# A change to a kernel

A Trainium2 kernel in Tile. Each change is traced through the code before it is run; then its result is given, and at the end why.

## The inputs

From the reference program:

~~~python
D_MODEL = 1024
BATCH = 1
SEQ = 256
DEPTH = 2
CHUNK = 64
D_A = 512
CONV_A_WIDTH = 31
D_B = 512
POOL_WINDOWS = (2, 4, 8, 16)
POOL_GROUPS = len(POOL_WINDOWS)
POOL_GROUP_DIM = D_B // POOL_GROUPS
D_MIX_EVEN = D_A + D_B
IN_EVEN = 2 * D_A + D_B
D_C = 512
CONV_C_WIDTH = 3
D_D = 512
SGU_BLOCK = 128
SGU_HEADS = 4
SGU_HEAD_DIM = D_D // SGU_HEADS
D_MIX_ODD = D_C + D_D
IN_ODD = 3 * D_C + 2 * D_D
D_FF_DENSE = 2816
N_EXPERTS = 8
TOP_K = 2
D_FF_EXPERT = 3584
ALPHA = (2 * DEPTH) ** 0.25
BETA = (8 * DEPTH) ** -0.25
LN_EPS = 1e-5
N_EVEN = (DEPTH + 1) // 2
N_ODD = DEPTH // 2
kernel_name = "hybrid_conv_pool_shortconv_sgu_moe_deepnorm"
~~~

The reference program's inputs, by name, type and shape:

~~~text
x: float32 [1, 256, 1024]
even_w_in: float32 [1, 1024, 1536]
even_conv_a_w: float32 [1, 31, 512]
even_conv_a_b: float32 [1, 512]
even_norm_a_g: float32 [1, 512]
even_norm_a_b: float32 [1, 512]
even_pool_w: float32 [1, 4, 128, 128]
even_pool_scale: float32 [1, 512]
even_w_out: float32 [1, 1024, 1024]
even_ln1_g: float32 [1, 1024]
even_ln1_b: float32 [1, 1024]
even_ffn_w_gate: float32 [1, 1024, 2816]
even_ffn_w_up: float32 [1, 1024, 2816]
even_ffn_w_down: float32 [1, 2816, 1024]
even_ln2_g: float32 [1, 1024]
even_ln2_b: float32 [1, 1024]
odd_w_in: float32 [1, 1024, 2560]
odd_conv_c_w: float32 [1, 3, 512]
odd_sgu_norm_g: float32 [1, 512]
odd_sgu_norm_b: float32 [1, 512]
odd_sgu_w: float32 [1, 4, 128, 128]
odd_sgu_b: float32 [1, 4, 128]
odd_w_out: float32 [1, 1024, 1024]
odd_ln1_g: float32 [1, 1024]
odd_ln1_b: float32 [1, 1024]
odd_router: float32 [1, 1024, 8]
odd_moe_w_gate: float32 [1, 8, 1024, 3584]
odd_moe_w_up: float32 [1, 8, 1024, 3584]
odd_moe_w_down: float32 [1, 8, 3584, 1024]
odd_ln2_g: float32 [1, 1024]
odd_ln2_b: float32 [1, 1024]
~~~

## The kernel

This version passes the check below. Parts that the changes do not touch are left out, as marked.

~~~python
from collections import deque
from contextlib import ExitStack
import concourse.bass as bass
import concourse.tile as tile
from concourse import mybir
from concourse._compat import with_exitstack
F32 = mybir.dt.float32
F32R = mybir.dt.float32r
I32 = mybir.dt.int32
U32 = mybir.dt.uint32
AF = mybir.ActivationFunctionType
OP = mybir.AluOpType
AX = mybir.AxisListType
PSUM = bass.MemoryType.PSUM
P = 128
T = 256
D = 1024
DB = D // P
FF = 2816
FE = 3584
# ... lines 21 to 23 left out
WIN_TAPS = 31
E_TAPS = 6
LNS = ("even_ln1", "even_ln2", "odd_ln1")
RSQRT_SEED = 0x5F3759DF
HI_BUFS, LO_BUFS = 6, 5
LOOK_HI, LOOK_LO = 4, 3
# ... lines 30 to 42 stand in the diff
HOLD_EARLY, HOLD_FF = 1, 9
CUT_FF, CUT_GATE = 3, 6
FIRST_CUT = 1
WARM = (6, 0, 0)
FAST1, HI1, LO1 = True, 5, 4
# ... lines 48 to 54 stand in the diff
    def __getitem__(self, at):
        p, k, f = at
        if isinstance(k, int):
            return self.tiles[k // 4][p, k % 4, f]
        q = k.start // 4
        return self.tiles[q][p, k.start - 4 * q:k.stop - 4 * q, f]
@with_exitstack
def tile_trunk(ctx: ExitStack, tc: tile.TileContext, a: dict, out: bass.AP, caps=CAPS, starts=STARTS,
               stop=None, dump=None):
    nc = tc.nc
    te, ve, se, pe_, sy = nc.tensor, nc.vector, nc.scalar, nc.gpsimd, nc.sync
    ctx.enter_context(tc.manual_schedule())
    consts = ctx.enter_context(tc.tile_pool(name="consts", bufs=1))
    rawp = ctx.enter_context(tc.tile_pool(name="rawp", bufs=RAW_BUFS))
    hip = ctx.enter_context(tc.tile_pool(name="hip", bufs=HI_BUFS))
    lop = ctx.enter_context(tc.tile_pool(name="lop", bufs=LO_BUFS))
    tok = ctx.enter_context(tc.tile_pool(name="tok", bufs=1))
    small = ctx.enter_context(tc.tile_pool(name="small", bufs=4))
    early = ExitStack()
    fx = ctx.enter_context(tc.tile_pool(name="fx", bufs=1, side="right"))
    big = early.enter_context(tc.tile_pool(name="big", bufs=1))
    lnp = early.enter_context(tc.tile_pool(name="lnp", bufs=1))
    psum = ctx.enter_context(tc.tile_pool(name="psum", bufs=4, space=PSUM))
    def bank(tag="mm"):
        return psum.tile([P, 512], F32, name=tag, tag=tag)
    def mm(o, lhsT, rhs, start, stop):
        te.matmul(o, lhsT, rhs, start=start, stop=stop)
# ... lines 82 to 84 left out
    def cols_chunk(w, c0):
        chunks.append((lambda: w[:, c0:c0 + 256].rearrange("(k p) f -> p k f", p=P), DB, 256))
    def rows_chunk(w, r0):
        chunks.append((lambda: w[r0:r0 + 256, :].rearrange("(k p) f -> p k f", p=P), 2, D))
    def block_chunk(w, r0, c0):
        chunks.append((lambda: w[r0:r0 + 512, c0:c0 + 512].rearrange("(k p) f -> p k f", p=P), 4, 512))
    def raw_half(n):
        c, h = divmod(n, 2)
        src, k, f = chunks[c]
        if c in ahead and ahead[c] in ("whi", "wlo"):
            if c not in raws:
                pool = hip if ahead[c] == "whi" else lop
                raws[c] = [pool.tile([P, k // 2, f], F32, name=ahead[c]) for _ in range(2)]
                for i, r in enumerate(raws[c]):
                    sy.dma_start(r, src()[:, i * k // 2:(i + 1) * k // 2, :])
            return raws[c][h]
        if c not in raws:
            tag = ahead.get(c, "raw")
            raws[c] = slot_pools[tag[:2]].tile([P, k, f], F32, name="raw", tag=tag)
# ... lines 104 to 107 left out
            elif c < len(chunks) - LAST_CUT:
# ... lines 109 to 112 left out
        return raws[c][:, :, h * P:(h + 1) * P] if k == DB else raws[c][:, h * k // 2:(h + 1) * k // 2, :]
# ... lines 114 to 116 left out
    def prep(hi_to, lo_to):
        hi_to, lo_to = (min(v, 2 * len(chunks) - 1) for v in (hi_to, lo_to))
        while made["hi"] <= hi_to:
# ... lines 120 to 122 left out
            if n not in his and n not in plain:
                his[n] = hip.tile(list(r.shape), F32R, name="whi")
                se.activation(his[n], r, AF.Copy)
        while made["lo"] <= lo_to:
            n = made["lo"]
            made["lo"] += 1
            if n not in los and n not in plain:
                r = raw_half(n)
                los[n] = lop.tile(list(r.shape), F32R, name="wlo")
                ve.tensor_tensor(los[n], r, his[n].bitcast(F32), op=OP.subtract)
    def spare_half():
        if not spare:
            two = rawp.tile([P, 2, D], F32R, name="held", tag="raw")
            spare.extend((two[:, 0, :], two[:, 1, :]))
        return spare.pop(0)
    def hold(n):
        r = raw_half(n)
        for d in (his, los):
            if n not in d:
                d[n] = spare_half().rearrange("p (k f) -> p k f", k=r.shape[1])
                if d is his:
                    se.activation(his[n], r, AF.Copy)
# ... lines 145 to 161 left out
    fg, fu, fd = a["even_ffn_w_gate"][0], a["even_ffn_w_up"][0], a["even_ffn_w_down"][0]
    o_in, o_out = a["odd_w_in"][0], a["odd_w_out"][0]
    mg, mu, md = a["odd_moe_w_gate"][0], a["odd_moe_w_up"][0], a["odd_moe_w_down"][0]
# ... lines 165 to 174 left out
    for i in range(NFP):
        cols_chunk(fg, i * 256)
        cols_chunk(fu, i * 256)
        if 0 < i < NFP - 1:
            rows_chunk(fd, (i - 1) * 256)
    for i in (NFP - 2, NFP - 1):
        rows_chunk(fd, i * 256)
    n_odd = 2 * len(chunks)
    for r0 in (0, 512):
        block_chunk(o_in, r0, 2048)
    for c0 in (1536, 1792, 1024, 1280, 512, 768, 0, 256):
        cols_chunk(o_in, c0)
# ... lines 187 to 193 stand in the diff
        if c in IN_HI + IN_LO:
            continue
        tag = min((v[0], t) for t, v in held_by.items() if t == "raw" or AHEAD[t][0] <= c < AHEAD[t][1])[1]
        held_by[tag] = held_by[tag][1:] + [c]
        if tag != "raw":
            ahead[n_moe // 2 + c] = tag
    passes = [[(p, n - n0) for p, n0 in starts if 0 <= n - n0 < NFB] for n in range(max(n0 for _, n0 in starts) + NFB)]
    plan = []
    for n, g in enumerate(passes):
        gate = [("g", p, f) for p, f in g]
        up = [("u", p, f) for p, f in g]
        dn = [("d", p, f) for p, f in passes[n - 1]] if n else []
        plan += gate + (dn + up if len(g) > 1 else up + dn)
    plan += [("d", p, f) for p, f in passes[-1]]
    last = starts[-1][0]
    spills, kept = {}, []
    for p, n0 in starts:
        kept = [(m, k) for m, k in kept if m + NFB > n0]
        spills[p] = []
        for _, n in _blocks(caps[p]):
            k = 2 if n == P else 1
            spills[p].append(sum(v for _, v in kept) + k > 4)
            if not spills[p][-1]:
                kept.append((n0, k))
    if len(passes[-1]) == 1 and caps[last] < P:
        plan.insert(len(plan) - 2, plan.pop(len(plan) - 5))
    def expert(p, w, r0, nr, c0, ncol):
        def src():
            if p and p not in eid_reg:
                eid_reg[p] = sy.value_load(ctli[0:1, p:p + 1], min_val=0, max_val=NE - 1)
            if p == 0:
                v = w[0, r0:r0 + nr, c0:c0 + ncol]
            else:
                v = w[bass.ds(eid_reg[p], 1), r0:r0 + nr, c0:c0 + ncol].rearrange("o r f -> (o r) f")
# ... lines 228 to 240 stand in the diff
    def stay_warm(n, w, m=None):
        m = w[:, 0:512] if m is None else m
        b = bank("acc") if n else None
        for _ in range(n):
            mm(b[:, :m.shape[1]], w[:, 0:P], m, True, True)
    ev = ctx.enter_context(ExitStack())
    evp = ev.enter_context(tc.tile_pool(name="evp", bufs=1))
# ... lines 248 to 255 left out
    X = tok.tile([P, 2, D], F32, name="tok")
# ... lines 257 to 277 left out
    def vec(n, j):
        i = 4 * names.index(n) + j
        return vecs[:, i:i + 1]
    def load_vecs():
        b = bank()
        te.transpose(b[:, 0:28], vrow, ident[:28, :28])
        te.transpose(b[:, 128:252], crow, ident[:124, :124])
        se.activation(vecs, b[:, 0:28], AF.Copy)
        se.activation(convw, b[:, 128:252], AF.Copy)
    def load_gains():
        b = bank("acc")
        te.transpose(b[:, 0:48], lrow, ident[:48, :48])
        se.activation(lnv, b[:, 0:48], AF.Copy)
    def split_T(src, dst, t):
        for q in range(2):
            b = bank()
# ... lines 294 to 296 left out
            split(dst[:, 4 * q:4 * q + 4, t * P:(t + 1) * P], dst[:, 4 * q:4 * q + 4, T + t * P:T + (t + 1) * P],
                  b3)
    def gained_T(dst, t, q, ln):
        bs = [bank("acc" if t else "mm") for _ in range(2)]
        for k in range(4):
            c = 4 * q + k
            o = bs[k // 2][:, k % 2 * P:(k % 2 + 1) * P]
            if t in quick:
                mm(o, X[:, t, c * P:(c + 1) * P], quick[t][0], True, True)
            else:
                te.transpose(o, X[:, t, c * P:(c + 1) * P], ident)
        for k in range(4):
            c = 4 * q + k
            o = bs[k // 2][:, k % 2 * P:(k % 2 + 1) * P]
            g, b = (lnv[:, 16 * LNS.index(ln) + i + c:][:, :1] for i in (0, 8))
# ... lines 312 to 315 left out
    def turn_split(dst, ln):
        cs = {}
        def turn(t, q, part):
            h = dst[:, 4 * q:4 * q + 4, t * P:(t + 1) * P]
            if part == 0:
                cs[t, q] = evac[0][:, 512 * q:512 * (q + 1)].rearrange("p (k f) -> p k f", k=4)
                gained_T(cs[t, q], t, q, ln)
                se.activation(h, cs[t, q], AF.Copy)
# ... lines 324 to 327 left out
    def ws_tile(w, xT, b=None, t=None):
        wh, wl = w
        if b is None:
            b = bank()
        o, ol = b, b[:, :T]
        if t is not None:
            o = ol = b.rearrange("p (s u f) -> p s u f", s=2, u=2)[:, :, t, :]
        for k in range(DB):
            x_, xl = xT[:, k, :], xT[:, k, :T]
            if t is not None:
                x_ = xl = x_.rearrange("p (s u f) -> p s u f", s=2, u=2)[:, :, t, :]
            if k < DB - 1:
                mm(o, wh[:, k, :], x_, k == 0, False)
                mm(ol, wl[:, k, :], xl, False, False)
            else:
                mm(ol, wl[:, k, :], xl, False, False)
                mm(o, wh[:, k, :], x_, False, True)
        return b
    evac = []
    def combine(b, o=None):
        c = evac[0][:, 1024 + T * (evac[1] % 2):][:, 0:T]
        se.activation(c, b[:, T:], AF.Copy)
        if o is None:
            o = evac[0][:, T * (evac[1] % 4):][:, 0:T]
        evac[1] += 1
        ve.tensor_tensor(o, b[:, :T], c, op=OP.add)
        return o
    def wm(o, lh, ll, wh, wl, start, stop):
        mm(o, lh, wh, start, False)
        mm(o, ll, wh, False, False)
        mm(o, lh, wl, False, stop)
    def split(dst_hi, dst_lo, y, scale=None):
        if scale is None:
            se.activation(dst_hi, y, AF.Copy)
            ve.tensor_tensor(dst_lo, y, dst_hi.bitcast(F32), op=OP.subtract)
        else:
            se.activation(dst_hi, y, AF.Copy, scale=scale)
            ve.scalar_tensor_tensor(dst_lo, y, scale, dst_hi.bitcast(F32), op0=OP.mult, op1=OP.subtract)
    def rstd_of(v):
        n = v.shape[1]
        def new(name):
            return small.tile([P, n], F32, name=f"{name}{n}", bufs=4 if n == 1 else 2)
        def times(y, h):
            u = new("ln_u")
# ... lines 372 to 377 left out
        e, y = new("ln_v"), new("ln_y")
        ve.tensor_scalar(e, v, EPS, None, op0=OP.add)
        ve.tensor_scalar(y.bitcast(I32), e.bitcast(I32), -0.5, float(RSQRT_SEED), op0=OP.mult, op1=OP.add)
        h = [new("ln_h") for _ in range(2)]
        for a_, f in zip(h, (-0.5, -1.6875)):
            ve.tensor_scalar(a_, e, f, None, op0=OP.mult)
        u, t, z, r = times(y, h[0]), new("ln_t"), new("ln_z"), new("ln_y")
        ve.scalar_tensor_tensor(t, u, 5.0 / 3.0, u, op0=OP.add, op1=OP.mult)
        ve.scalar_tensor_tensor(z, t, 1.25, y, op0=OP.add, op1=OP.mult)
# ... lines 387 to 393 stand in the diff
        return slice(h * 512, (h + 1) * 512)
    def stats(parts):
        st = small.tile([P, len(parts), 6], F32, name="ln_st")
        for i, s in enumerate(parts):
            ve.bn_stats(st[:, i, :], s)
        return aggregate(st)
    def residual(xres, acc, t, h, st):
        s = slice(h * 512, (h + 1) * 512)
        ve.scalar_tensor_tensor(xres[:, t, s], xres[:, t, s], ALPHA, acc, op0=OP.mult, op1=OP.add)
        ve.bn_stats(st[:, h, :], xres[:, t, s])
    quick = {}
    def unit(t, st, fast):
# ... lines 406 to 412 stand in the diff
                s = slice(h * 512, (h + 1) * 512)
                se.activation(r[:, s], r[:, s], AF.Identity, bias=off)
            rs = rstd_of(mv[:, 1:2])
            diag = lnp.tile([P, P], F32, name="rstds", bufs=2)
            ve.tensor_scalar(diag, ident, rs, None, op0=OP.mult)
            quick[t] = diag, rs
            return
        rs = rstd_of(mv[:, 1:2])
        ve.tensor_scalar(off, mv[:, 0:1], rs, -1.0, op0=OP.mult, op1=OP.mult)
        for h in range(2):
            s = slice(h * 512, (h + 1) * 512)
            se.activation(r[:, s], r[:, s], AF.Identity, scale=rs, bias=off)
    def level(t):
        if t in quick:
            for h in range(2):
                r = X[:, t, half(h)]
                se.activation(r, r, AF.Copy, scale=quick[t][1])
    def affine(gb, t, h):
        r = X[:, t, half(h)]
        ve.tensor_tensor(r, r, gb[0][:, half(h)], op=OP.mult)
        ve.tensor_tensor(r, r, gb[1][:, half(h)], op=OP.add)
    def gains(which, rows):
        for i, w in enumerate(("_g", "_b")):
            pe_.dma_start(rows[:, i, :], bcast(a[which + w][0], D))
        return rows[:, 0, :], rows[:, 1, :]
    def residual_ln(acc, lhs, ws, which, turn, nxt, more, last=False):
        sts = [small.tile([P, 2, 6], F32, name="ln_st") for _ in range(2)]
        left = [[(h, i) for h in range(2) for i in range(len(ws))] for _ in range(2)]
        if which == "even_ln1":
            left[0].sort(key=lambda o: (o[1] > 1, o[1] if o[1] < 2 else 0))
        def rows(t, upto):
            while left[t] and len(left[t]) > 2 * len(ws) - upto:
                h, i = left[t].pop(0)
                s = half(h)
                lh, ll = lhs(i, t)
                wm(acc[t][h], lh, ll, ws[i][0][:, 0, s], ws[i][1][:, 0, s], False, i == len(ws) - 1)
        rows(0, 8)
        rows(1, 8 if last else TURN_AT[0])
        for h in range(2):
            residual(X, acc[0][h], 0, h, sts[0])
        unit(0, sts[0], not last)
        residual(X, acc[1][0], 1, 0, sts[1])
        if last:
            residual(X, acc[1][1], 1, 1, sts[1])
        turn(0, 0, 0)
        rows(1, TURN_AT[1])
        turn(0, 1, 0)
        rows(1, 8)
        turn(0, 0, 1)
        if not last:
            residual(X, acc[1][1], 1, 1, sts[1])
        turn(0, 1, 1)
        at = state["use"]
        prep(state["use"] + (more if last or not FAST1 else HI1), made["lo"] - 1)
        unit(1, sts[1], FAST1 and not last)
        prep(state["use"] + more, state["use"] + (0 if last else more - 1 if not FAST1 else LO1))
        if last:
            stay_warm(WAIT[0], ws[-1][0][:, 0, :])
        nxt(0, 0)
        if last:
# ... lines 473 to 476 left out
        if not last:
            prep(at + more, at + more - 1)
# ... lines 479 to 485 left out
    def out_proj(yT, hook=None, plain_y=None):
        acc = [[bank("acc") for _ in range(2)] for _ in range(2)]
        ks = (4, 5, 6, 7, 0, 1, 2, 3)
# ... lines 489 to 555 left out
        for _ in range(min(n, len(bg))):
# ... lines 557 to 559 left out
    held = [fx.tile([P, n, P], F32, name="diag", tag=tag) for n, tag in ((16, "ft"), (4 * E_TAPS - 16, "fd"))]
# ... lines 561 to 583 left out
    for pair in range(2):
# ... lines 585 to 599 left out
    bs = [bank("acc") for _ in range(2)]
# ... lines 601 to 618 left out
    bs = [bank("acc") for _ in range(2)]
# ... lines 620 to 626 left out
    bs = [bank("acc") for _ in range(2)]
# ... lines 628 to 639 left out
    def conv_norm(i):
# ... lines 641 to 644 left out
        bs = []
# ... lines 646 to 649 left out
        mv = small.tile([P, 2, 2], F32, name="ln_mv2", bufs=1)
# ... lines 651 to 708 left out
        ve.tensor_tensor(s, s, sg, op=OP.mult)
# ... lines 710 to 719 left out
    acc, lhs, ws = out_proj(yT, hook, yb if PLAIN_Y else None)
    ev.close()
    fe = ctx.enter_context(tc.tile_pool(name="fe", bufs=1, side="right"))
    evac.append(fe.tile([P, 2048], F32, name="evac", tag="fe"))
# ... lines 724 to 732 left out
    acc = [[bank("acc") for _ in range(2)] for _ in range(2)]
# ... lines 734 to 751 left out
    fy = ctx.enter_context(tc.tile_pool(name="fy", bufs=1, side="right"))
    slot_pools.update(ra=rawp, f0=fx, f1=fx, fd=fx, ft=fx, fe=fe, fa=fy, fb=fy, fc=fy)
    fa = fy.tile([P, 2, 1024], F32, name="fa")
    fb = fy.tile([P, 2 * 1024 + 4], F32, name="fb")
    fc = fy.tile([P, 4, 512], F32, name="fc")
# ... lines 757 to 779 left out
    def gate_norm(t):
        mv = stats([vd[:, t, :]])
# ... lines 782 to 796 left out
    for pair in range(2):
# ... lines 798 to 804 left out
    for pair in range(2):
# ... lines 806 to 813 left out
        ve.tensor_tensor(s, b, sbs, op=OP.add)
# ... lines 815 to 820 left out
    for pair in range(2):
# ... lines 822 to 832 left out
    for pair in range(2):
# ... lines 834 to 856 left out
    slots = {}
    for n in sorted({n0 for c in caps for _, n0 in _blocks(c)}):
# ... lines 859 to 861 left out
        slots[n] = t_
    def cst(shape, name, dt=F32):
        return consts.tile(shape, dt, name=name)
    m8, idx, idf = cst([P, 2, NE], "m8"), cst([P, 2, NE], "idx", U32), cst([P, 2, NE], "idf")
    xrT = []
    def logits_T(t, q, part):
        if part == 0:
            if not xrT:
                two = big.tile([P, 2, DB, P], F32, name="xrt", tag="big")
                xrT.extend(two[:, i] for i in range(2))
            gained_T(xrT[t][:, 4 * q:4 * q + 4, :], t, q, "odd_ln1")
    def logits(t, part):
        if part:
            return
        b = bank()
        for k in range(DB):
            mm(b[:, :NE], xrT[t][:, k, :], rt[:, k, :], k == 0, k == DB - 1)
# ... lines 879 to 881 left out
    acc, lhs, ws = out_proj(yT)
    gb = gains("odd_ln1", fx.tile([P, 2, D], F32, name="rows", tag="fd"))
    residual_ln(acc, lhs, ws, "odd_ln1", logits_T, logits, 4, True)
# ... lines 885 to 891 left out
    ve.tensor_tensor(sel, e1, e2, op=OP.add)
# ... lines 893 to 895 left out
    se.activation(warm, sm[:, 1, 0:1], AF.Silu)
    b = bank()
    mm(b[:, 0:8], upper, sel[:, 0, :], True, True)
    mm(b[:, 8:16], upper, sel[:, 1, :], True, False)
    mm(b[:, 8:16], ones, sel[:, 0, :], False, True)
    bc = bank()
    mm(bc[:, 0:8], ones, sel[:, 0, :], True, False)
    mm(bc[:, 0:8], ones, sel[:, 1, :], False, True)
    stay_warm(WAIT[3], ws[-1][0][:, 0, :])
    s1, cnt = vals[:, 0:2, :], vals[:, 5, :]
    ve.scalar_tensor_tensor(s1, b[:, 0:16].rearrange("p (t e) -> p t e", t=2), 1.0, sel, op0=OP.add,
                            op1=OP.mult)
    gates = vals[:, 2:4, :]
    def gating():
        ve.tensor_scalar(sm[:, 2, :], sm[:, 1, :], 1.0, None, op0=OP.add)
        ve.reciprocal(sm[:, 2, :], sm[:, 2, :])
        ve.tensor_tensor(sm[:, 3, :], sm[:, 1, :], sm[:, 2, :], op=OP.mult)
        ve.tensor_tensor(e1, e1, sm[:, 2, :, None].to_broadcast([P, 2, NE]), op=OP.mult)
        ve.tensor_tensor(e2, e2, sm[:, 3, :, None].to_broadcast([P, 2, NE]), op=OP.mult)
        ve.tensor_tensor(gates, e1, e2, op=OP.add)
# ... lines 916 to 933 stand in the diff
    s1P, gateP = valsP[:, 0:2, :], valsP[:, 2:4, :]
    oh = cst([P, NE, NE], "oh")
    sq = [P, NE, NE]
    ctli = cst([P, NE + 1], "ctli", I32)
    def ranking():
        key, rank = cst([P, NE], "key"), cst([P, NE], "rank")
        ve.scalar_tensor_tensor(key, cnt, 8.0, keyofs, op0=OP.mult, op1=OP.add)
        c = mop.tile([P, 6, NE, NE], F32, name="bypos", tag="mh", bufs=2)
        ve.tensor_tensor(c[:, 0], key[:, None, :].to_broadcast(sq), key[:, :, None].to_broadcast(sq), op=OP.is_gt)
        ve.tensor_reduce(rank, c[:, 0], axis=AX.X, op=OP.add)
        ve.tensor_tensor(oh, iota_p, rank[:, None, :].to_broadcast(sq), op=OP.is_equal)
        ve.tensor_tensor(c, oh[:, None, :, :].to_broadcast([P, 6, NE, NE]),
                         vals[:, :, None, :].to_broadcast([P, 6, NE, NE]), op=OP.mult)
        ve.tensor_reduce(valsP, c, axis=AX.X, op=OP.add)
        ve.tensor_tensor(key, valsP[:, 5, :], capt, op=OP.is_gt)
        ve.tensor_copy(ctli[:, 0:NE], valsP[:, 4, :])
        ve.tensor_reduce(ctli[:, NE:NE + 1], key, axis=AX.X, op=OP.max)
    blocks = [_blocks(c) for c in caps]
    Xg, Sg = {}, {}
    many = {}
    def nth(what):
        many[what] = many.get(what, -1) + 1
        return many[what]
    def part_of(pool, tag, n, shape, dt):
        i = nth(tag)
        if i == 0:
            many[tag, 0] = pool.tile([P, n] + shape, dt, name=tag + "s", tag=tag)
        return many[tag, 0][:, i % n]
# ... lines 962 to 965 left out
    def slot64(i):
        if i % 4 == 0:
            return own()[:, 0:512].rearrange("p (k s) -> p k s", s=64)
        if "f1" not in many:
            many["f1"] = fx.tile([P, 3, DB, 64], F32, name="f1k", tag="f1")
        return many["f1"][:, i % 4 - 1]
    def own():
        if "fe" not in many:
            many["fe"] = fe.tile([P, 2048], F32, name="fek", tag="fe")
        return many["fe"]
    def picked(wide):
        i = nth(wide)
        if not wide:
            return slot64(i - 1) if i else mop.tile([P, DB, 64], F32, name="xg0", tag="xgw", bufs=1)
        return mop.tile([P, DB, 2 * P], F32R, name="xgw", bufs=1) if i % 2 else \
            fx.tile([P, DB, 2 * P], F32R, name="xgw2", tag="f0")
    def taker(p, wide):
        i = nth(("sgT", wide))
        if p in (0, last):
            return mop.tile([P, T], F32R if wide else F32, name="sgT", bufs=1)
        if not wide:
            return own()[:, 512 + T * (i % 6):][:, 0:T]
        return keep(fy, "fa")[:, 2:4, :].rearrange("p a (k s) -> p (a k) s", s=T)[:, i % 4, :]
    def plain_picked(xg, q, b):
        se.activation(xg[:, 4 * q:4 * q + 4, 0:b.shape[2]], b, AF.Copy)
    def first_picked(xg, q, b):
        for k in range(4):
            c = 4 * q + k
            g_, b_ = (lnv[:, 16 * LNS.index("odd_ln1") + i + c:][:, :1] for i in (0, 8))
            if k < 2:
                se.activation(xg[:, c, :], b[:, k, :], AF.Identity, scale=g_, bias=b_)
            else:
                ve.tensor_scalar(xg[:, c, :], b[:, k, :], g_, b_, op0=OP.mult, op1=OP.add)
    def gather(p, bi):
        base, n = blocks[p][bi]
        it, wide = slots[n], n == P
        S = mop.tile([P, 2, P], F32, name="S", bufs=2)
# ... lines 1003 to 1009 left out
        if p == last:
            G = mop.tile([P, 2, P], F32, name="S", bufs=2)
            for t in range(2):
                ve.tensor_scalar(G[:, t, :], it, sv[:, t, p:p + 1], gate(p, t), op0=OP.is_equal, op1=OP.mult)
        xg = picked(wide)
# ... lines 1015 to 1020 stand in the diff
                       t == 0, t == 1)
# ... lines 1022 to 1149 stand in the diff
                    ends.append((p, bi))
                else:
                    finish(p, bi)
            if p == max((n0, i, q) for i, (q, n0) in enumerate(starts) if n0 == dict(starts)[p])[2]:
                while ends:
                    finish(*ends.popleft())
    ends = deque()
    def finish(p, bi):
        at = max(clock["n"] + 2, clock["free"])
        clock["free"] = at + 8
        d = at - clock["n"]
        if blocks[p][bi][1] < P:
# ... lines 1162 to 1173 stand in the diff
        for y, b in zip(ysum[p, bi], banks):
            if f == 0:
                ve.tensor_copy(y, b)
            else:
                ve.tensor_tensor(y, y, b, op=OP.add)
    parts = {}
    def settle(p, bi, h):
        y = (ysum if spills[p][bi] else macc)[p, bi][h]
        hi, lo = (keep(fy, "fa")[:, i, :] for i in range(2))
        split(hi, lo, y)
        parts[p, bi, h] = hi, lo
    def settled(p, bi):
        if spills[p][bi]:
            parts[p, bi] = ysum[p, bi][0]
            return
        b = macc[p, bi][0]
        y = parts[p, bi] = part_of(fy, "fc", 4, [512], F32)[:, 0:b.shape[1]]
        se.activation(y, b, AF.Copy)
    def gate(p, t):
# ... lines 1193 to 1219 stand in the diff
    prep(state["use"] + FILL[0], state["use"] + FILL[1])
    drain()
    for t in range(2):
        for h in range(2):
            affine(gb, t, h)
    later(4, flip)
    prep(state["use"] + FILL[2], state["use"] + FILL[3])
    total = []
    def start_total():
        total.append(fx.tile([P, 2, D], F32, name="total", tag="ft"))
        for i in range(4):
            t, s = i // 2, slice(i % 2 * 512, (i % 2 + 1) * 512)
            later(1 + 3 * i, pe_.tensor_scalar, total[0][:, t, s], X[:, t, s], ALPHA, None, OP.mult)
    def over_capacity():
        R = total[0]
        flag = nc.values_load(ctli[0:1, NE:NE + 1], min_val=0, max_val=1)
        with tc.If(flag > 0):
            capE, over = cst([P, NE], "capE"), cst([P, 2, NE], "over")
            c = small.tile([P, NE, NE], F32, name="bypos", bufs=1)
            ve.tensor_tensor(c, oh, capt[:, :, None].to_broadcast(sq), op=OP.mult)
            ve.tensor_reduce(capE, c.rearrange("p a e -> p e a"), axis=AX.X, op=OP.add)
# ... lines 1241 to 1243 left out
            xf = fx.tile([P, DB, T], F32, name="xf", tag="f0")
            for t in range(2):
                for q in range(2):
                    b = bank()
                    for k in range(4):
                        te.transpose(b[:, k * P:(k + 1) * P], X[:, t, (4 * q + k) * P:(4 * q + k + 1) * P], ident)
                    se.activation(xf[:, 4 * q:4 * q + 4, t * P:(t + 1) * P], b.rearrange("p (k f) -> p k f", k=4),
                                  AF.Copy)
            for e in range(NE):
                with tc.For_i(0, FE, P) as f0:
                    wgu = fy.tile([P, 2, DB, P], F32, name="fbgu", tag="fc")
                    for i, w in enumerate((mg, mu)):
                        sy.dma_start(wgu[:, i], w[e][:, bass.ds(f0, P)].rearrange("(k p) f -> p k f", p=P))
                    wdt = fx.tile([P, D], F32, name="fbd", tag="f1")
                    sy.dma_start(wdt, md[e][bass.ds(f0, P), :])
                    bs = [bank(), bank()]
# ... lines 1260 to 1266 stand in the diff
                        for h in range(2):
                            sl = slice(h * 512, (h + 1) * 512)
                            b = bank()
                            mm(b, s[:, t * P:(t + 1) * P], wdt[:, sl], True, True)
                            ve.scalar_tensor_tensor(R[:, t, sl], b, over[:, t, e:e + 1], R[:, t, sl], op0=OP.mult,
                                                    op1=OP.add)
# ... lines 1273 to 1283 stand in the diff
            later(1, gather, *gathers[item])
        if n == end - IF_AT:
            drain()
            for c in range(made["hi"] // 2, state["use"] // 2 + RAW_BUFS):
                raw_half(2 * c)
            over_capacity()
# ... lines 1290 to 1302 stand in the diff
            project(*item)
    drain()
    lnf = mop.tile([P, 2, D], F32, name="lnf", tag="xgw", bufs=1)
    for i, n in enumerate(("odd_ln2_g", "odd_ln2_b")):
        pe_.dma_start(lnf[:, i, :], bcast(a[n][0], D))
    for bi in range(len(blocks[last])):
        if spills[last][bi]:
# ... lines 1310 to 1316 stand in the diff
                ve.tensor_copy(y[64:P], b[64:P])
            else:
                se.activation(ysum[last, bi][0], macc[last, bi][0], AF.Copy)
                ve.tensor_copy(ysum[last, bi][1], macc[last, bi][1])
    for t in range(2):
        for h in range(2):
            nb = len(blocks[last])
            for bi in range(nb):
                if (t, h) not in F:
                    F[t, h] = bank()
                y, r = (ysum[last, bi][h], slice(0, P)) if blocks[last][bi][1] == P else \
                    (ysum[last, bi][0], slice(64 * h, 64 * h + 64))
                mm(F[t, h], Sg[last, bi][r, t * P:(t + 1) * P].bitcast(F32), y[r],
                   bi == 0 and (t, h) not in CARRY, bi == nb - 1)
    mv = small.tile([P, 2, 2], F32, name="ln_mv2", bufs=1)
    less = small.tile([P, 2], F32, name="ln_less", bufs=1)
    y = total[0]
    for t in range(2):
        st = small.tile([P, 2, 6], F32, name="ln_st")
        for h in range(2):
            if (t, h) not in CARRY:
                ve.tensor_tensor(y[:, t, half(h)], F[t, h], y[:, t, half(h)], op=OP.add)
                F[t, h] = y[:, t, half(h)]
            ve.bn_stats(st[:, h, :], F[t, h])
        ve.bn_aggr(mv[:, t, :], st)
        ve.tensor_scalar(less[:, t:t + 1], mv[:, t, 0:1], -1.0, None, op0=OP.mult)
        for h in range(2):
            se.activation(y[:, t, half(h)], F[t, h], AF.Identity, bias=less[:, t:t + 1])
    rs = rstd_of(mv[:, :, 1])
    for t in range(2):
        for h in range(2):
            r = y[:, t, half(h)]
            ve.scalar_tensor_tensor(r, r, rs[:, t:t + 1], lnf[:, 0, half(h)], op0=OP.mult, op1=OP.mult)
            ve.tensor_tensor(r, r, lnf[:, 1, half(h)], op=OP.add)
            sy.dma_start(out[0][t * P:(t + 1) * P, half(h)], r)
# ... lines 1352 to 1358 left out
def kernel(**inputs):
# ... lines 1360 to 1363 left out
    arrays, args = {}, {}
    for name in _INS:
        v = _np.ascontiguousarray(inputs[name])
        arrays[f"in_{name}"] = v
        args[name] = nc.dram_tensor(f"in_{name}", v.shape, mybir.dt.from_np(v.dtype), kind="ExternalInput").ap()
    o = nc.dram_tensor("out_0", (1, T, D), F32, kind="ExternalOutput").ap()
    with tile.TileContext(nc) as tc:
        tile_trunk(tc, args, o)
    r = _run(nc, [arrays], core_ids=[0])
    return r.results[0]["out_0"]
~~~

## The check

Each version is built for the chip and then run in the instruction-level simulator with its race detector on. The run must end, and the outputs must be finite and agree with the reference within bounds. A version can fail by a data race, a semaphore race, a deadlock, NaN or inf, wrong values, a read of memory that it has not written, or a refusal by the build. The simulator fills memory that was never written with NaN and refuses most reads of bytes that still belong to an earlier tile. Tile gives a tile its slot at its first write; tiles of one tag take their slots in the order in which the code first writes them, while other ready work may be reordered; a deadlock over slots is found when the kernel is built.

## Change 1, to the kernel above

~~~diff
--- before.py
+++ after.py
@@ -30,13 +30,13 @@
 RAW_BUFS = 8
 WAIT = (6, 12, 6, 2)
 CARRY = {(1, 0): 1, (1, 1): 2, (0, 0): 3, (0, 1): 3}
-IF_AT = 10
+IF_AT = 7
 CARRY_AT = 1
 LAST_CUT = 2
-AHEAD = {"ft": (0, 50), "fd": (20, 24), "fa": (2, 18), "fc": (3, 48), "fe": (7, 50), "fb": (8, 56), "f0": (9, 18), "f1": (10, 60)}
+AHEAD = {"ft": (0, 50), "fd": (20, 24), "fa": (2, 17), "fc": (3, 48), "fe": (7, 50), "fb": (8, 56), "f0": (9, 16), "f1": (10, 60)}
 IN_HI, IN_LO = (15, 16, 17), (18, 19)
 TAIL, TAIL_HI, TAIL_LO = 12, 2, 1
-RANK_AT = 3
+RANK_AT = 1
 FILL = (5, 2, 5, 4)
 PUMPS = (9, 9, 10, 6, 10)
 PLAIN_B, PLAIN_Y = 0, 1
@@ -48,7 +48,8 @@
 ZL = (1, 3)
 TURN_AT = (6, 6)
 CAPS = (64, 160, 128, 128, 64, 64, 64, 32)
-STARTS = ((0, 0), (2, 4), (4, 7), (1, 11), (7, 11), (5, 14), (3, 18), (6, 21))
+STARTS = ((0, 0), (2, 2), (4, 4), (1, 6), (7, 6), (5, 8), (3, 10), (6, 12))
+FBLOCKS = ((0, 1024), (1024, 1024), (2048, 1024), (3072, 512))
 class Halves:
     def __init__(self, tiles):
         self.tiles = tiles
@@ -187,7 +188,7 @@
     for r0 in (512, 768, 0, 256):
         rows_chunk(o_out, r0)
     n_moe = 2 * len(chunks)
-    NFB = FE // 512
+    NFB = len(FBLOCKS)
     held_by = {"raw": [-1] * 8}
     held_by.update({tag: [-2] for tag in AHEAD})
     for c in range(max(c1 for _, c1 in AHEAD.values())):
@@ -228,13 +229,15 @@
             return v.rearrange("(k p) f -> p k f", p=P)
         chunks.append((src, nr // P, ncol))
     for what, p, f in plan:
-        for h in range(2):
+        f0, nf = FBLOCKS[f]
+        for h in range(nf // 256):
             if not any(n == P for _, n in _blocks(caps[p])):
                 plain.update((2 * len(chunks), 2 * len(chunks) + 1))
             if what == "d":
-                expert(p, md, f * 512 + h * 256, 256, 0, D)
+                expert(p, md, f0 + h * 256, 256, 0, D)
             else:
-                expert(p, mg if what == "g" else mu, h * 512, 512, f * 512, 512)
+                rows = D * 256 // nf
+                expert(p, mg if what == "g" else mu, h * rows, rows, f0, nf)
     for tag, cs in (("whi", IN_HI), ("wlo", IN_LO)):
         for c in cs:
             ahead[n_moe // 2 + c] = tag
@@ -387,7 +390,7 @@
         ve.scalar_tensor_tensor(r, times(z, h[1]), 2.25, z, op0=OP.add, op1=OP.mult)
         return r
     def aggregate(st):
-        mv = small.tile([P, 2], F32, name="ln_mv")
+        mv = small.tile([P, 2], F32, name="ln_mv", bufs=2)
         ve.bn_aggr(mv, st)
         return mv
     def half(h):
@@ -406,7 +409,7 @@
         r = X[:, t, :]
         quick.pop(t, None)
         mv = aggregate(st)
-        off = small.tile([P, 1], F32, name="ln_off")
+        off = small.tile([P, 1], F32, name="ln_off", bufs=2)
         if fast:
             ve.tensor_scalar(off, mv[:, 0:1], -1.0, None, op0=OP.mult)
             for h in range(2):
@@ -916,18 +919,33 @@
         ve.tensor_copy(cnt, bc[:, 0:8])
     mop = ctx.enter_context(tc.tile_pool(name="mop", bufs=2, reuse_waits="tile"))
     events = {}
-    clock = {"n": 0, "free": 0}
-    def later(d, f, *args):
-        events.setdefault(clock["n"] + d, []).append((f, args))
-    def tick():
+    clock = {"n": 0, "free": 0, "banks": 0}
+    due = deque()
+    def later(d, f, *args, banks=0):
+        events.setdefault(clock["n"] + d, []).append((f, args, banks))
+    def take(n=1):
+        clock["banks"] += n
+        assert clock["banks"] <= 4
+    def frees(f, *args, n=1):
+        def done():
+            f(*args)
+            take(-n)
+        events.setdefault(clock["n"] + 1, []).append((done, (), -n))
+    def tick(kept=0):
         clock["n"] += 1
-        for f, args in events.pop(clock["n"], ()):
+        new = events.pop(clock["n"], [])
+        for f, args, banks in new:
+            if banks < 0:
+                f(*args)
+        due.extend(e for e in new if e[2] >= 0)
+        while due and clock["banks"] + due[0][2] + kept * (due[0][2] > 0) <= 4:
+            f, args, banks = due.popleft()
             f(*args)
     def drain():
-        while events:
+        while events or due:
             tick()
-    def step():
-        tick()
+    def step(kept=0):
+        tick(kept)
         n = state["use"]
         return use(), raw_half(n)
     valsP = cst([P, 6, NE], "valsP")
@@ -1015,6 +1033,7 @@
         Xg[p, bi] = xg
         def pick(q):
             b = bank()
+            take()
             for k in range(4):
                 for t in range(2):
                     mm(b[:, k * n:(k + 1) * n], X[:, t, (4 * q + k) * P:(4 * q + k + 1) * P], S[:, t, 0:n],
@@ -1022,128 +1041,167 @@
             ks = slice(4 * q, 4 * q + 4)
             b = b[:, 0:4 * n].rearrange("p (k f) -> p k f", k=4)
             if wide:
-                later(1, split, xg[:, ks, 0:n], xg[:, ks, n:2 * n], b)
+                frees(split, xg[:, ks, 0:n], xg[:, ks, n:2 * n], b)
             else:
-                later(1, first_picked if (p, bi) == (0, 0) else plain_picked, xg, q, b)
+                frees(first_picked if (p, bi) == (0, 0) else plain_picked, xg, q, b)
         def flip():
             b = bank()
+            take()
             for t in range(2):
                 te.transpose(b[:, t * P:(t + 1) * P], G[:, t, :], ident)
             o = Sg[p, bi] = taker(p, wide)
-            later(1, se.activation, o.bitcast(F32) if p == last else o, b[:, :T], AF.Copy)
-        later(1, pick, 0)
-        later(2, pick, 1)
+            frees(se.activation, o.bitcast(F32) if p == last else o, b[:, :T], AF.Copy)
+        later(1, pick, 0, banks=1)
+        later(2, pick, 1, banks=1)
         if (p, bi) != (0, 0):
-            later(4, flip)
+            later(4, flip, banks=1)
         return flip
     sgate, mh = {}, {}
     def late():
         if "fd" not in many:
             many["fd"] = fx.tile([P, 2048], F32, name="fdk", tag="fd")
         return many["fd"]
-    def row0():
-        i = nth("row0") % 2
-        return late()[:, 512 * i:512 * (i + 1)]
-    def over_halves(p, mms):
+    def row0(i=0, n=1):
+        return late()[:, 512 * i:512 * (i + n)]
+    def over_halves(p, f, mms, kept=0):
         kinds = [n for _, n in blocks[p]]
-        for pair in range(2):
-            got = [(h,) + step() for h in (2 * pair, 2 * pair + 1)] if len(kinds) > 1 else None
-            if got is None:
-                for h in (2 * pair, 2 * pair + 1):
-                    mms[kinds[0]](h, 0, *step())
+        for pair in range(FBLOCKS[f][1] // 256):
+            hs = (2 * pair, 2 * pair + 1)
+            if len(kinds) == 1:
+                for h in hs:
+                    mms[kinds[0]](h, 0, *step(0 if h else kept))
                 continue
-            for bi in (1, 0) if pair == 0 else (0, 1):
+            got = [(h,) + step(0 if pair else kept) for h in hs]
+            for bi in (1, 0) if pair % 2 == 0 else (0, 1):
                 for h, w, raw in got:
                     mms[kinds[bi]](h, bi, w, raw)
     def project(what, p, f):
-        bs = [bank() for _ in blocks[p]]
+        nf = FBLOCKS[f][1]
+        kb, half_f = 1024 // nf, nf // 2
+        n_banks = sum(nf // 512 if n == P else 1 for _, n in blocks[p])
+        bs = []
+        def sums(bi):
+            if not bs:
+                bs.extend([bank() for _ in range(nf // 512 if n == P else 1)] for _, n in blocks[p])
+                take(n_banks)
+            return bs[bi]
         def wide_mm(h, bi, w, raw):
-            for j in range(2):
-                k = 2 * h + j
+            for j in range(kb):
+                k = kb * h + j
                 l = Xg[p, bi][:, k, :]
-                wm(bs[bi], l[:, 0:P], l[:, P:2 * P], w[0][:, j, :], w[1][:, j, :], k == 0, k == DB - 1)
+                for c, b in enumerate(sums(bi)):
+                    s = slice(512 * c, 512 * c + 512)
+                    wm(b, l[:, 0:P], l[:, P:2 * P], w[0][:, j, s], w[1][:, j, s], k == 0, k == DB - 1)
         def narrow_mm(h, bi, w, raw):
-            for j in range(2):
-                k = 2 * h + j
+            for j in range(kb):
+                k = kb * h + j
                 for c in range(2):
-                    mm(bs[bi][64 * c:64 * c + 64, 0:256], Xg[p, bi][:, k, :], raw[:, j, 256 * c:256 * c + 256],
-                       k == 0, k == DB - 1)
+                    mm(sums(bi)[0][64 * c:64 * c + 64, 0:half_f], Xg[p, bi][:, k, :],
+                       raw[:, j, half_f * c:half_f * (c + 1)], k == 0, k == DB - 1)
         def slim_mm(h, bi, w, raw):
-            for j in range(2):
+            for j in range(kb):
+                k = kb * h + j
                 for c in range(2):
-                    at = 64 * j + 32 * c
-                    mm(bs[bi][at:at + 32, 0:256], Xg[p, bi][:, 2 * h + j, 0:32], raw[:, j, 256 * c:256 * c + 256],
-                       h == 0, h == 3)
-        over_halves(p, {P: wide_mm, 64: narrow_mm, 32: slim_mm})
+                    at = 64 * (k % 2) + 32 * c
+                    mm(sums(bi)[0][at:at + 32, 0:half_f], Xg[p, bi][:, k, 0:32],
+                       raw[:, j, half_f * c:half_f * (c + 1)], k < 2, k >= DB - 2)
+        over_halves(p, f, {P: wide_mm, 64: narrow_mm, 32: slim_mm}, n_banks)
         for bi, (base, n) in enumerate(blocks[p]):
-            later(1, shaped, p, f, what, bi, bs[bi] if n == P else bs[bi][:, 0:256])
-    def shaped(p, f, what, bi, v):
-        n = v.shape[1]
-        slim = blocks[p][bi][1] == 32
-        if slim:
-            i = 512 + 5 * T * (nth("sums32") % 2)
-            t = own()[0:64, i:i + T]
-            se.activation(t, v[64:P], AF.Copy)
-            ve.tensor_tensor(t, v[0:64], t, op=OP.add)
-            v = t
+            frees(shaped, p, f, what, bi, bs[bi] if n == P else [bs[bi][0][:, 0:half_f]], n=len(bs[bi]))
+    def shaped(p, f, what, bi, vs):
+        nf = FBLOCKS[f][1]
+        wide, slim = blocks[p][bi][1] == P, blocks[p][bi][1] == 32
         if what == "g":
-            if p == 0:
-                s = mop.tile([P, n], F32, name="sgate", bufs=1)
-            elif n == 512:
-                s = row0()
+            if wide:
+                s = row0(0, 2)[:, 0:nf]
+            elif p == 0 or slim:
+                s = mop.tile([P, 512], F32, name="sgate", bufs=1)[0:64 if slim else P, 0:nf // 2]
             else:
-                i = 4 + nth("sgate") % 4
-                s = late()[:, n * i:n * (i + 1)]
+                s = row0(2 + nth("sgate") % 2)[:, 0:nf // 2]
+            sgate[p, f, bi] = s
             if slim:
-                s = s[0:64]
-            sgate[p, f, bi] = s
-            se.activation(s, v, AF.Silu)
+                v = vs[0]
+                se.activation(s, v[64:P], AF.Copy)
+                ve.tensor_tensor(s, v[0:64], s, op=OP.add)
+                vs = [s]
+            for i, v in enumerate(vs):
+                n = v.shape[1]
+                se.activation(s[:, n * i:n * (i + 1)], v, AF.Silu)
             return
         s = sgate.pop((p, f, bi))
-        ve.tensor_tensor(s, v, s, op=OP.mult)
-        later(1, turned, p, f, bi, s)
+        if slim:
+            v = vs[0]
+            for i in range(nf // 2 // T):
+                t, c = own()[0:64, 512 + 5 * T * i:][:, 0:T], slice(T * i, T * (i + 1))
+                se.activation(t, v[64:P, c], AF.Copy)
+                ve.tensor_tensor(t, v[0:64, c], t, op=OP.add)
+                ve.tensor_tensor(s[:, c], t, s[:, c], op=OP.mult)
+        else:
+            for i, v in enumerate(vs):
+                c = slice(v.shape[1] * i, v.shape[1] * (i + 1))
+                ve.tensor_tensor(s[:, c], v, s[:, c], op=OP.mult)
+        mh.setdefault((p, f), {})[bi] = []
+        for i in range(len(vs)):
+            c = slice(vs[i].shape[1] * i, vs[i].shape[1] * (i + 1))
+            later(1 + i, turned, p, f, bi, s[:, c], banks=1)
     def turned(p, f, bi, s):
         b = bank()
+        take()
         m, n = s.shape
         for k in range(n // P):
             te.transpose(b[:, k * m:(k + 1) * m], s[:, k * P:(k + 1) * P], ident[:m, :m])
-        later(1, parted if n == 512 else copied, p, f, bi, b[:, 0:n // P * m])
+        frees(parted if blocks[p][bi][1] == P else copied, p, f, bi, b[:, 0:n // P * m])
     def parted(p, f, bi, v):
         y = mop.tile([P, 4, 2 * P], F32R, name="mh", bufs=2)
         split(y[:, :, 0:P], y[:, :, P:2 * P], v.rearrange("p (k s) -> p k s", k=4))
-        mh.setdefault((p, f), {})[bi] = y
+        mh[p, f][bi].append(y)
     def copied(p, f, bi, v):
-        y = part_of(fy, "fb", 8, [256], F32) if p else mop.tile([P, 256], F32, name="mh0", tag="mh", bufs=2)
+        if p:
+            y = part_of(fy, "fb", 4, [512], F32)
+        else:
+            y = mop.tile([P, 512], F32, name="mh0", tag="mh", bufs=2) if f < starts[1][1] else row0(2 + f % 2)
         y = y[:, 0:v.shape[1]]
         ve.tensor_copy(y, v)
-        mh.setdefault((p, f), {})[bi] = y
+        mh[p, f][bi].append(y)
     macc, ysum = {}, {}
     def down(p, f):
+        nf = FBLOCKS[f][1]
+        for bi, (_, n) in enumerate(blocks[p]):
+            while len(mh[p, f][bi]) < (nf // 512 if n == P else 1):
+                tick()
         rows = mh.pop((p, f))
         spill = spills[p]
-        for bi, (_, n) in enumerate(blocks[p]):
-            if f == 0 or spill[bi]:
-                macc[p, bi] = [bank("mm" if spill[bi] else "acc")[:, 0:256 if n == 32 else 512]
-                               for _ in range(2 if n == P else 1)]
+        n_banks = sum((2 if n == P else 1) * spill[bi] for bi, (_, n) in enumerate(blocks[p]))
+        new = [bi for bi in range(len(spill)) if f == 0 or spill[bi]]
+        def sums(bi):
+            if new:
+                for i in new:
+                    n = blocks[p][i][1]
+                    macc[p, i] = [bank("mm" if spill[i] else "acc")[:, 0:256 if n == 32 else 512]
+                                  for _ in range(2 if n == P else 1)]
+                take(n_banks)
+                new.clear()
+            return macc[p, bi]
         def ends_of(bi, j):
-            return (f == 0 or spill[bi]) and j == 0, (f == NFB - 1 or spill[bi]) and j == 3
+            return (f == 0 or spill[bi]) and j == 0, (f == NFB - 1 or spill[bi]) and j == nf // P - 1
         def wide_mm(j, bi, w, raw):
-            l = rows[bi][:, j, :]
+            l = rows[bi][j // 4][:, j % 4, :]
             for h in range(2):
                 s = slice(h * 512, (h + 1) * 512)
-                wm(macc[p, bi][h], l[:, 0:P], l[:, P:2 * P], w[0][:, 0, s], w[1][:, 0, s], *ends_of(bi, j))
+                wm(sums(bi)[h], l[:, 0:P], l[:, P:2 * P], w[0][:, 0, s], w[1][:, 0, s], *ends_of(bi, j))
         def narrow_mm(j, bi, w, raw):
             n = blocks[p][bi][1]
-            at = (j % 2 * 2 + j // 2) * n
+            nb = nf // 256
+            at = (j % nb * 2 + j // nb) * n
             for c in range(P // n):
-                mm(macc[p, bi][0][n * c:n * c + n, :], rows[bi][:, at:at + n], raw[:, 0, 8 * n * c:8 * n * (c + 1)],
+                mm(sums(bi)[0][n * c:n * c + n, :], rows[bi][0][:, at:at + n], raw[:, 0, 8 * n * c:8 * n * (c + 1)],
                    *ends_of(bi, j))
-        over_halves(p, {P: wide_mm, 64: narrow_mm, 32: narrow_mm})
+        over_halves(p, f, {P: wide_mm, 64: narrow_mm, 32: narrow_mm}, n_banks)
         if f == NFB - 1 and p == last:
             return
         for bi in range(len(blocks[p])):
             if spill[bi]:
-                later(1, spilled, p, f, bi, macc[p, bi])
+                frees(spilled, p, f, bi, macc[p, bi], n=len(macc[p, bi]))
         if f == NFB - 1:
             for bi in range(len(spill)):
                 if spill[bi]:
@@ -1162,12 +1220,12 @@
             later(d, settled, p, bi)
             k = 64 // blocks[p][bi][1]
             for i in range(2 * k):
-                later(d + 3 + (3 - k) * i, scatter_few, p, bi, i // k, i % k)
+                later(d + 3 + (3 - k) * i, scatter_few, p, bi, i // k, i % k, banks=2)
             return
         for h in range(2):
             later(d + 4 * h, settle, p, bi, h)
             for t in range(2):
-                later(d + 4 * h + 3 + t, scatter, p, bi, t, h)
+                later(d + 4 * h + 3 + t, scatter, p, bi, t, h, banks=1)
     def spilled(p, f, bi, banks):
         if f == 0:
             ysum[p, bi] = [part_of(fy, "fc", 4, [512], F32)[:, 0:b.shape[1]] for b in banks]
@@ -1193,27 +1251,28 @@
         return gates[:, t, 0:1] if p == 0 else gateP[:, t, p:p + 1]
     def scatter(p, bi, t, h):
         b = bank()
+        take()
         for i, y in enumerate(parts[p, bi, h]):
             mm(b, Sg[p, bi][:, t * P:(t + 1) * P], y, i == 0, i == 1)
-        later(1, taken, p, t, half(h), b)
+        frees(taken, p, t, half(h), b)
     def scatter_few(p, bi, t, i):
         n = blocks[p][bi][1]
         for h in range(2):
             b, c = bank(), 64 // n * h + i
+            take()
             r, b = slice(n * c, n * c + n), b[:, 0:8 * n]
             mm(b, Sg[p, bi][r, t * P:(t + 1) * P], parts[p, bi][r, :], True, True)
-            later(1, taken, p, t, slice(8 * n * c, 8 * n * c + 8 * n), b)
+            frees(taken, p, t, slice(8 * n * c, 8 * n * c + 8 * n), b)
     def taken(p, t, s, b):
         r = total[0][:, t, s]
         ve.scalar_tensor_tensor(r, b, gate(p, t), r, op0=OP.mult, op1=OP.add)
     gathers = {}
-    at = len(passes)
-    for n, g in reversed(list(enumerate(passes))):
-        for p in [p for p, f in reversed(g) if n and f == 0]:
-            at = min(at, n)
-            for bi in reversed(range(len(blocks[p]))):
-                at -= 1
-                gathers[("u",) + passes[at][-1]] = (p, bi)
+    at = len(plan)
+    for n, p in reversed([(plan.index(("g", p, 0)), p) for p, n0 in starts if n0]):
+        at = min(at, n - 1)
+        for bi in reversed(range(len(blocks[p]))):
+            at -= 1
+            gathers[plan[at]] = (p, bi)
     total_at = plan.index(("d", starts[0][0], NFB - 1)) - 3
     flip = gather(0, 0)
     gating()
@@ -1260,7 +1319,7 @@
                     for i in range(2):
                         for k in range(DB):
                             mm(bs[i][:, :T], wgu[:, i, k, :], xf[:, k, :], k == 0, k == DB - 1)
-                    s = mop.tile([P, T], F32, name="fbh", tag="sgate", bufs=1)
+                    s = mop.tile([P, 512], F32, name="fbh", tag="sgate", bufs=1)[:, 0:T]
                     se.activation(s, bs[0][:, :T], AF.Silu)
                     ve.tensor_tensor(s, s, bs[1][:, :T], op=OP.mult)
                     for t in range(2):
@@ -1273,11 +1332,12 @@
     F = {}
     def carry(t, h):
         F[t, h] = bank("acc" if t else "mm")
+        take(0 if t else 1)
         mm(F[t, h], ident, total[0][:, t, half(h)], True, False)
     end = len(plan) - len(passes[-1])
     for n, item in enumerate(plan):
         if n == RANK_AT:
-            ranking()
+            later(4, ranking)
         if n == total_at:
             start_total()
         if item in gathers:
@@ -1290,13 +1350,13 @@
         if n == end - CARRY_AT:
             for (t, h), d in CARRY.items():
                 if d < 4:
-                    later(d, carry, t, h)
+                    later(d, carry, t, h, banks=0 if t else 1)
         if n >= end:
             drain()
         if n == len(plan) - 1:
             for (t, h), d in CARRY.items():
                 if d >= 4:
-                    later(d - 3, carry, t, h)
+                    later(d - 3, carry, t, h, banks=0 if t else 1)
         if item[0] == "d":
             down(*item[1:])
         else:
@@ -1310,7 +1370,7 @@
             spilled(last, NFB - 1, bi, macc[last, bi])
         else:
             n = len(macc[last, bi])
-            ysum[last, bi] = [row0() for _ in range(n)]
+            ysum[last, bi] = [row0(i) for i in range(n)]
             if n == 1:
                 y, b = ysum[last, bi][0], macc[last, bi][0]
                 se.activation(y[0:64], b[0:64], AF.Copy)
~~~

### Trace

1. Hunks in order.
 - Constants: `IF_AT`, `AHEAD` ends for fa and f0, `RANK_AT`, new `STARTS`, `FBLOCKS` of widths 1024, 1024, 1024, 512.
 - `NFB` becomes 4. The chunk builder emits nf/256 chunks per item.
 - `ln_mv` and `ln_off` get bufs=2.
 - The clock gains a count of "mm" banks, a `due` queue, `take` and `frees`.
 - `gather` counts its banks.
 - `row0`, `over_halves`, `project`, `shaped`, `turned`, `parted`, `copied` and `down` are rewritten for wider blocks. Touched tags: mop "sgate" (bufs=1), "mh" (bufs=2), "fd", "fe", "fb".
 - Scatters are counted, gathers are placed in `plan` order, fbh takes the "sgate" shape, carry banks are counted, ranking is delayed, and the final `row0(i)` is indexed.

2. Chunk shapes. For nf=1024, `rows = D * 256 // nf` = 256, so a chunk is [128, 2, 1024], 8 KiB, and each half has one k row; `kb`=1. `over_halves` runs 4 pairs, 8 halves, so k is 0..7. For f=3, nf=512: rows 512, chunk [128, 4, 512], `kb`=2, 4 halves, k 0..7. A down item consumes 8 halves of 128 rows for 1024, or 4 for 512. The offsets end at 3072+512=3584. The counts agree.

3. Passes. With `NFB`=4 they are 0:[0f0], 1:[0f1], 2:[0f2,2f0], 3:[0f3,2f1], 4:[2f2,4f0], 5:[2f3,4f1], 6:[4f2,1f0,7f0], 7:[4f3,1f1,7f1], 8:[1f2,7f2,5f0], 9:[1f3,7f3,5f1], 10:[5f2,3f0], and so on up to 15:[6f3]. "acc" banks: at start 6, p4 keeps 1 and p1 takes 2+1, which makes 4, so p7 spills. At start 8, p4 is dropped and p5 fits.

4. Can the bank count exceed 4? `frees` registers its release at clock+1, and `tick` runs entries with negative banks first. Gather, turned and scatter banks therefore come back at the next tick. A project's `step(kept)` then admits due work only up to 4 - kept, and `sums` takes at most 3 (p1: 2+1). In the two-block case both steps of pair 0 carry `kept`. `assert clock["banks"] <= 4` holds there.

5. Are the `AHEAD` slots free when retaken? The p2 gather sits at plan[4] = d0f0, chunks 16 to 19. Ticks are per half: gather at half 32, pick at 33, split into f0 at 34 (chunk 17), fa written near half 37 (chunk 18). The bounds 16 and 17 come before those. fd is first made by `row0(0, 2)` after g2f0 (chunks 24 to 27), past bound 24. p4's gather and the total begin at chunk 56, past 50. Those slots are in order.

6. "mh" slots. Ranking's bypos is consumed at once; p0f0 and p0f1 take the two buffers, and p0f2 and p0f3 go to `row0(2)` and `row0(3)`. A wide block takes two tiles per f, and in every pass with more than one member the downs precede the ups, so p2, p1 and p3 each find two freed tiles. Does p4's sgate in `row0(2)` overwrite p0f2? d0f2 is in pass 3 and g4f0 in pass 4, so it does not.

7. Narrow parts in fb: 4 slots of 512. Pass 6 writes 4f2, 1f0, 7f0; pass 7 reads those three before it writes the next three. For p6 the order is d6f2, d6f1, d6f3, with four distinct slots for f0..f3. Each value outlives its read.

8. The If moves to before g6f2. It reallocates f0, f1 and fc. p6's xg is the sixth narrow pick, `slot64(4)`, in fe, so f1 can be taken; p3 has finished with f0 in pass 13; fc's users were drained. This place holds.

9. Gate storage, one trip at a time. The wide branch uses fd columns 0..1023, and only one wide expert has an open gate at once (2, then 1, then 3). Plain narrow uses `row0(2 + nth("sgate") % 2)`. The third branch is `elif p == 0 or slim: s = mop.tile([P, 512], F32, name="sgate", bufs=1)[0:64 if slim else P, 0:nf // 2]`. Which blocks are slim together? p7 has cap 32. p1 has cap 160; `_blocks` is left out, but the kernel's widths are 128, 64 and 32, and 160 - 128 = 32. `starts` puts both at 6.

10. Run pass 6: `plan += gate + (dn + up if len(g) > 1 else up + dn)` gives g4f2, g1f0, g7f0, d2f3, d4f1, u4f2, u1f0, u7f0. After g1f0, `shaped` writes sgate tile A for (1,0,1), and `sgate[p, f, bi] = s` keeps it. After g7f0, `shaped` for (7,0,0) asks for sgate tile B in the same tag with one buffer, and its first write is `se.activation(s, v[64:P], AF.Copy)`. B gets its slot only when all of A's readers are done.

11. Where is A last read? In `shaped` for "u" of p1: `ve.tensor_tensor(s[:, c], t, s[:, c], op=OP.mult)`, and then in the transposes of `turned`. The multiply needs t, written by `se.activation(t, v[64:P, c], AF.Copy)`, which comes later in the ScalarE order than B's blocked copy. The ScalarE queue is strict FIFO, as the Trainium skill's PSUM page states, and the kernel uses `manual_schedule()`. The split of u1f0's wide weights also needs later ScalarE copies into whi. So B's copy waits for A's release, and that release waits for ScalarE work behind B's copy. This is a cycle.

12. Could the earlier form have avoided this? It took a different quarter of "fd" for each narrow gate (`i = 4 + nth("sgate") % 4`), so two open gates had distinct bytes. The new branch has one. `reuse_waits="tile"` does not free A early: it concerns the bytes of released pools, not a slot handed on inside one pool, and A still has readers. If `_blocks(160)` gave 64 for the rest, p1's gate would go to `row0` and the cycle would vanish; a cap of 160 instead of 192 speaks against that.

13. Remaining places. Slim sums use fe columns from 512 and from 1792, which are taker slots 0 and 5; those indices fall to p0 and p6, which use mop. fbh in "sgate" comes after the slim gates. Carry takes two counted banks next to a one-bank project. No further fault is visible.

14. Weighing: the single sgate buffer, held by two slim blocks in pass 6, is independent of timing and is found while slots are assigned at build. The only unseen support is the split of 160 into 128 and 32. The forecast is a deadlock over slots.

Verdict before the run: it deadlocks (chance of passing: 14 in 100).

### Result

The version deadlocked.

~~~text
DeadlockException: Deadlock detected!
Tile sgate_5543 (needed by I-5544, InstActivation from kernel.py::1124) is waiting for a slot of tag 'sgate' (without tag= or offset=, a tile's tag is its name) of pool 'mop' (bufs=1); all of that tag's slots are held by sgate_5500.
Tile raw_5628 (needed by I-5629, InstDMACopy from kernel.py::110) is waiting for a slot of tag 'raw' (without tag= or offset=, a tile's tag is its name) of pool 'rawp' (bufs=8); all of that tag's slots are held by raw_5529, raw_5547, raw_5563, raw_5577, raw_5585, raw_5594, raw_5607, raw_5616.
If the tiles on a line above must be live at the same time, raise bufs= for their tag or give some of them another tag.
  line 1430, in kernel: with tile.TileContext(nc) as tc:
~~~

## Trying a fix

Steps 9 to 11 found this. Waiting `sgate_5543` is the gate of p7f0, with the slim `se.activation(s, v[64:P], AF.Copy)`; holder `sgate_5500` is p1f0's slim gate. The eight `raw` tiles, 5529 to 5616, and waiting `raw_5628` are the queue behind it. A repair needs separate bytes for the two open gates.

~~~diff
--- before.py
+++ after.py
@@ -1115,8 +1115,8 @@
             if wide:
                 s = row0(0, 2)[:, 0:nf]
-            elif p == 0 or slim:
+            elif p == 0 or slim and not bi:
                 s = mop.tile([P, 512], F32, name="sgate", bufs=1)[0:64 if slim else P, 0:nf // 2]
             else:
-                s = row0(2 + nth("sgate") % 2)[:, 0:nf // 2]
+                s = row0(3 if slim else 2)[0:64 if slim else P, 0:nf // 2]
             sgate[p, f, bi] = s
             if slim:
~~~

p1's slim gate moves to `row0(3)`, p7 alone uses "sgate", and plain narrow gates stay in `row0(2)`, so no bytes are added. p0f2 and p0f3 are read before those rows are retaken, and only one plain narrow gate is open per pass. The risk is back-to-back u5f1 and g5f2: a `turned` delayed by bank counting must still precede the next gate's write, with eight halves between. A second fault hidden by the deadlock also remains possible. Chance of passing: 77 in 100.

The patched version passed the check.

The run confirms that separate storage removes the deadlock; the patched version was not run on a chip. The patch cures the fault at no cost in bytes, but gives up the alternation of plain narrow gates. "p7 alone uses "sgate"" is false: p0's gates and `fbh` use it too. "stay in `row0(2)`" is false: they alternated with `row0(3)`. The pair u5f1 and g5f2 is not the only one at risk: u4f1 and g4f2 also stand back to back in `plan`, with the same eight halves before the next gate's write. That p1 has a slim block rests on the left-out `_blocks`.

## Why change 1 failed

The rule comes from the message: a tile waits until a slot of its tag is free. The in-order issue on ScalarE at the build comes from the kernel's `manual_schedule()`; that the ScalarE queue is strict FIFO comes from the Trainium skill's PSUM page. Before the change, `late()[:, n * i:n * (i + 1)]` gave slim gates separate pieces of "fd", so experts 1 and 7, which then shared pass 11, did not compete for one slot.

On a chip. The build stops while the instructions are being ordered, so no program exists and nothing reaches a chip.

The trace in hindsight. The real cause was reached: steps 10 and 11 decided it. Three side statements are false. Step 6, "A wide block takes two tiles per f": with `nf // 512` it is two for f 0 to 2 and one for f=3. Step 12, "a different quarter of "fd"": n is 256 of 2048 columns, an eighth, with i from 4 to 7. Step 13, "Carry takes two counted banks next to a one-bank project": the carries are scheduled at item `end - CARRY_AT`, which is d6f1, and only d6f3 follows, so they run beside downs and no project. None of the three touches the finding. Steps 9, 12 and 14 rested on the left-out `_blocks` for the split of 160 into 128 and 32; the message and the passing run agree with that split. No second fault was named, and the patched version shows none.

To carry over. When the gates of two experts can be open at the same time and a change chooses where they are stored, list every tile of that tag still open between its gate and its last read (here the transposes of `turned`), and compare the count with bufs. Then check whether the release needs work queued behind the blocked first write.
